# A change to a kernel

A Trainium2 kernel in raw Bass. Each change is traced through the code before it is run; then its result is given, and at the end why.

## The inputs

From the reference program:

~~~python
D_MODEL = 1024
BATCH = 1
SEQ = 1024
DEPTH = 1
DEC_BATCH = 8
DEC_SEQ = 8
PAST_LEN = 4096
PAGE_SIZE = 128
POOL_WINDOWS = (2, 4, 8, 16)
POOL_GROUPS = len(POOL_WINDOWS)
POOL_GROUP_DIM = D_MODEL // 8
POOL_DIM = POOL_GROUPS * POOL_GROUP_DIM
POOL_STATE = max(POOL_WINDOWS) - 1
N_HEADS = 8
QK_NOPE = 64
QK_ROPE = 32
QK_HEAD = QK_NOPE + QK_ROPE
V_HEAD = 64
Q_LORA = 384
KV_LORA = 256
ATTN_DIM = N_HEADS * V_HEAD
ROPE_THETA = 10000.0
SCALE = QK_HEAD ** -0.5
Q_BLOCK = 128
NEG = -1e30
N_BRANCH = 2
OFF_KV = Q_LORA
OFF_KR = OFF_KV + KV_LORA
OFF_POOL = OFF_KR + QK_ROPE
OFF_GATE = OFF_POOL + POOL_DIM
IN_COLS = OFF_GATE + N_BRANCH * D_MODEL
PEER_HEADS = 8
PEER_NKEYS = 128
PEER_EXPERTS = PEER_NKEYS * PEER_NKEYS
PEER_QDIM = 256
PEER_HALF = PEER_QDIM // 2
PEER_TOPK = 16
PEER_BLOCK = 128
EPS = 1e-6
kernel_name = 'pool_mla_peer_hybrid_step'
~~~

The reference program's inputs, by name, type and shape:

~~~text
x_prompt: float32 [1, 1024, 1024]
x_sample: float32 [8, 8, 1024]
cache_ckv: float32 [1, 320, 128, 256]
cache_krope: float32 [1, 320, 128, 32]
state_pool: float32 [1, 8, 15, 512]
page_table: int32 [8, 32]
norm1_w: float32 [1, 1024]
w_in: float32 [1, 1024, 3232]
q_lat_norm_w: float32 [1, 384]
w_q_up: float32 [1, 384, 8, 96]
kv_lat_norm_w: float32 [1, 256]
w_uk: float32 [1, 256, 8, 64]
w_uv: float32 [1, 256, 8, 64]
q_norm_w: float32 [1, 96]
k_norm_w: float32 [1, 96]
w_attn_br: float32 [1, 512, 1024]
pool_lin_w: float32 [1, 4, 128, 128]
pool_scale: float32 [1, 512]
w_pool_br: float32 [1, 512, 1024]
w_out: float32 [1, 1024, 1024]
norm2_w: float32 [1, 1024]
peer_w_q: float32 [1, 1024, 2048]
peer_keys: float32 [1, 8, 2, 128, 128]
peer_u: float32 [1, 16384, 1024]
peer_v: float32 [1, 16384, 1024]
~~~

## The kernel

This version passes the check below. Parts that the changes do not touch are left out, as marked.

~~~python
from contextlib import ExitStack
import concourse.bass as bass
from concourse import mybir
F32 = mybir.dt.float32
U32 = mybir.dt.uint32
I32 = mybir.dt.int32
ALU = mybir.AluOpType
ACT = mybir.ActivationFunctionType
AX = mybir.AxisListType.X
ds = bass.ds
D, SEQ, DB, DQ = 1024, 1024, 8, 8
P = 128
KD = D // P
NS = DB * DQ
TOK = SEQ + NS
PT = SEQ // P
H, DN, DR, DH = 8, 64, 32, 96
QL, KL = 384, 256
G, STATE = 4, 15
PAD = 16
PAGE, NPAGES, NPHYS = 128, 32, 320
GP = 4
NK, TOPK = 128, 16
# ... lines 24 to 26 left out
ROUTES = PT * H + H // 2
# ... lines 28 to 49 left out
def need(eng, sem, value):
    if value > 0:
        eng.wait_ge(sem, value)
# ... lines 53 to 58 left out
N_IDS = ROUTES * TOPK
# ... lines 60 to 65 left out
def build(nc, I, O):
    with ExitStack() as ctx:
        ar = Arena(ctx.enter_context(nc.sbuf_tensor("arena", [P, TOP], F32)))
        const = ctx.enter_context(nc.sbuf_tensor("const", [P, CONST_COLS], F32))
        C, col = {}, 0
        for name, w in CONSTS:
# ... lines 72 to 78 stand in the diff
        sem = lambda n: ctx.enter_context(nc.semaphore(n))
        ps = ctx.enter_context(nc.psum_tensor("ps", [P, 8, 512], F32))
        rt = Route(env, sem)
        ex = Experts(env, sem, ps, rt)
        groups, tile, base = [], 0, None
        for i, tiles in enumerate(GROUPS_OF):
            groups.append(paced(i, tile, tiles, base))
            base, tile = groups[-1].done_at + (2 if i else 0), tile + tiles
        assert ex.end + GROUP_WORDS <= HALO, (ex.end, HALO)
        pr = Prompt(env, ex.end, ex.spare, sem, ps, rt, ex, groups)
        pg = Pages(env, ex.end, sem, ps, base + 8)
        sm = Sample(env, pg.end, ex.end, sem, ps, pg, pr)
        assert sm.end <= HALO, (sm.end, HALO)
        assert sm.last_store() <= route_slot(PT * H)
        block = ctx.enter_context(nc.Block())
        after = groups[1:] + [None]
# ... lines 95 to 177 left out
    def after(self, name, more=0):
# ... lines 179 to 183 left out
        self.i, self.tile0, self.tiles, self.base = i, tile0, tiles, base
        self.T, self.first, self.last = tiles * P, i == 0, tile0 + tiles == PT
# ... lines 186 to 229 left out
        self.at, self.after = p.at, p.after
# ... lines 231 to 234 left out
class Prompt:
    def __init__(self, env, r0, extra, sem, ps, rt, ex, groups):
        self.nc, self.I, self.O, self.C, self.env, self.ps, self.rt, self.ex, self.groups = (
            env["nc"], env["I"], env["O"], env["C"], env, ps, rt, ex, groups)
# ... lines 239 to 242 left out
        def take(*dims):
            nonlocal w
            n = 1
            for d in dims:
                n *= d
            w += n
            return self.ar.at(w - n, P, *dims)
        self.wukT, self.qlat0, self.qrope0 = take(H, KL), take(2, H * NS), take(H * NS)
        self.us, self.uspart = take(G, DB * (STATE + DQ)), [take(DB, STATE + DQ) for _ in range(2)]
        self.rows, self.zls = take(KL + DR), take(G, NS)
# ... lines 253 to 256 left out
        (self.sq_done, self.ss_done, self.std_done, self.xn_done, self.chunk_done, self.chunk_out, self.lat_done, self.kr_out) = (
            sem("a_" + n) for n in ("sq_done", "ss_done", "std_done", "xn_done", "chunk_done", "chunk_out", "lat_done", "kr_out"))
# ... lines 259 to 262 left out
        self.v_stored, self.k_stored, self.out_stored = [sem(f"b_v_stored{s}") for s in range(2)], sem("b_k_stored"), sem("b_out_stored")
        self.kT_in, self.vv_in = [sem(f"c_kT_in{s}") for s in range(2)], sem("c_vv_in")
        (self.s_done, self.max_done, self.exp_done, self.t_done, self.t_out, self.pv_done, self.o_out, self.at_done, self.at_out) = (
            sem("c_" + n) for n in ("s", "max", "exp", "t", "t_out", "pv", "o_out", "at", "at_out"))
        self.m_in = [sem(f"e_m_in{s}") for s in range(2)]
        self.gate_done, self.branch_done, self.sig_done, self.mix_done = (sem("e_" + n) for n in ("gate", "branch", "sig", "mix"))
        self.wout_in, self.res_in = [sem(f"f_wout_in{s}") for s in range(3)], sem("f_res_in")
        (self.h_done, self.h_out, self.root2_done, self.xn2_done, self.tp_done, self.tp_out, self.rows_stored) = (
            sem("f_" + n) for n in ("h", "h_out", "root2", "xn2", "tp", "tp_out", "rows"))
        self.p_in = [sem(f"g_p_in{s}") for s in range(3)]
        self.q_done, self.q_out, self.k_done, self.k_out = (sem("g_" + n) for n in ("q", "q_out", "k", "k_out"))
        self.stored = [sem(f"g_stored{b}") for b in range(2)]
# ... lines 275 to 280 left out
    def buf(self, word, *dims, parts=P):
        return self.ar.at(self.r0 + word, parts, *dims)
# ... lines 283 to 318 left out
    def pr(self, s):
# ... lines 320 to 324 left out
    def attn(self, g):
        return self.buf(16960, g.tiles, 512)
    def attnT(self, g):
        return self.buf(18496, 4, g.T)
    def m_ring(self, s):
        return self.buf((3072, 9216)[s], 24, P)
    def sig(self, g, s):
        return self.buf(16960 + 768 * s, 2, g.T)
    def prod(self, g):
        return self.buf(6144, 2, g.T)
    def mixed(self, g):
        return self.buf(12288, KD, g.T)
    def w_out(self, k):
        return self.buf((6912, 7936, 3072, 4096, 5120, 0, 1024, 2048)[k], D)
    def x_row(self, t):
# ... lines 340 to 347 stand in the diff
        return self.buf((12288, 13440, 18496)[s], 9, P)
    def qb(self, g, s):
        return self.buf(14592 + 384 * s, g.T)
    def score_rows(self, g, s):
        return self.buf(9216 + 768 * s, g.tiles, 2, NK)
    def cols(self, g):
        return slice(g.col0, g.col0 + g.T)
# ... lines 355 to 373 left out
    def begin(self, main, g):
        sp = main.to(0 if g.first else self.groups[g.i - 1].at("s1"))
        I, cols = self.I, self.cols(g)
        if g.first:
            sp.dma_start(self.xnT(g)[:, :, 0:g.T], I["xT"][:, :, cols]).then_inc(self.x_in, 16)
# ... lines 379 to 385 stand in the diff
            self.load_item(sp, g, j)
        for s, name in enumerate(("cos", "sin")):
            sp.dma_start(self.tab(g, s)[:, 0:g.T], I[name][:, cols]).then_inc(self.tabs_in, 16)
            if g.first:
                sp.dma_start(self.tab(g, s)[:, g.T:], I[name][:, SEQ:SEQ + NS]).then_inc(self.tabs_in, 16)
        if g.first:
            sp.dma_start(self.spread[0:H], I["spread"]).then_inc(self.units_in, 16)
# ... lines 393 to 398 stand in the diff
        width = 1024 if j < 13 else 768 if j < 17 else 512
        sp.dma_start(self.slot(j % 3)[:, 0:width], src).then_inc(self.w_in[j % 3], 16)
# ... lines 401 to 405 left out
        sp = main.to(g.after("k3"))
        sp.wait_ge(self.up_done, 10 * g.i + 4)
        self.load_item(sp, g, 14)
    def keep(self, main, g):
        O, T = self.O, g.T
        sp = main.to(g.after("k3"))
# ... lines 412 to 414 left out
        sp.dma_start(O["kropeT"][:, self.cols(g)], self.krT(g)[0:DR, 0:T]).then_inc(self.out_stored, 16)
        if g.first:
            sp.dma_start(O["ckvT"][:, :, SEQ:SEQ + NS], self.cT(g)[:, :, T:]).then_inc(self.out_stored, 16)
            sp.dma_start(O["kropeT"][:, SEQ:SEQ + NS], self.krT(g)[0:DR, T:]).then_inc(self.out_stored, 16)
# ... lines 419 to 423 left out
        sp = main.to(g.after(f"v{g.tiles - 1}"))
        sp.wait_ge(self.v_done, g.tile0 + g.tiles)
        self.load_item(sp, g, 15)
        for s in range(6):
            sp = main.to(g.after(f"sk{s}", 1))
            sp.wait_ge(self.head_out, 12 * g.i + 1 + s)
            dst = self.env["kn_dram"][s * P:(s + 1) * P, self.cols(g)] if s < 4 else self.env["kr_dram"][(s - 4) * P:(s - 3) * P, self.cols(g)]
            sp.dma_start(dst, self.k_out6(g)[:, s, 0:g.T]).then_inc(self.k_stored, 16)
# ... lines 432 to 436 left out
        if g.first:
            sp.wait_ge(self.sample_out, 2)
            sp.dma_start(self.env["new_rows"], self.rows[0:NS]).then_inc(self.out_stored, 16)
        sp = main.to(g.after("q5"))
# ... lines 441 to 446 left out
    def load_key(self, sp, g, h):
        n, kT = (g.tile0 + g.tiles) * P, self.kT(h % 2)
        sp.dma_start(kT[0:DN, 0:n], self.env["kn_dram"][h * DN:(h + 1) * DN, 0:n]).then_inc(self.kT_in[h % 2], 16)
        sp.dma_start(kT[64:96, 0:n], self.env["kr_dram"][h * DR:(h + 1) * DR, 0:n]).then_inc(self.kT_in[h % 2], 16)
    def load_keys(self, main, g):
        sp = main.to(g.after("lin3", 1))
        tiles = g.tile0 + g.tiles
        sp.wait_ge(self.k_stored, 96 * (g.i + 1))
        sp.wait_ge(self.out_stored, self.outs_need(g) - (48 if g.first else 0))
# ... lines 456 to 471 left out
    def load_merge(self, main, g):
        I, last = self.I, len(g.units) - 1
        sp = main.to(g.after(f"a{last - 2}"))
        sp.wait_ge(self.s_done, g.unit0 + last + 1)
        sp.dma_start(self.m_ring(0), I["w_merge"][0]).then_inc(self.m_in[0], 16)
        sp = main.to(g.after("a_end"))
# ... lines 478 to 485 left out
        sp = main.to(g.after("branch6"))
# ... lines 487 to 489 left out
        sp = main.to(g.after("gate7"))
        sp.wait_ge(self.gate_done, KD * g.i + 8)
        for k in range(5, KD):
            sp.dma_start(self.w_out(k), I["w_out"][:, k, :]).then_inc(self.wout_in[2], 16)
        sp = main.to(g.after("branch7"))
# ... lines 495 to 501 stand in the diff
            tile = g.tile0 + t
            dst = slice(tile * P, (tile + 1) * P)
# ... lines 504 to 522 stand in the diff
        by_unit = self.env["s_dram"][0:PT * 8].rearrange("(t u) p c -> t u p c", u=8)
        for h in range(H):
            for s in range(2):
# ... lines 526 to 530 left out
            if g.first and h >= 4:
# ... lines 532 to 535 left out
            for j in range(4):
                dst = by_unit[g.tile0:g.tile0 + g.tiles, 4 * m + j, 32 * i:32 * i + 32, :].rearrange("t p c -> p t c")
                sp.dma_start(dst, self.score_rows(g, h % 2)[32 * j:32 * j + 32].rearrange("p t s k -> p t (s k)")).then_inc(self.stored[h % 2], 16)
            if h == 3:
                sp = main.to(g.after("s8", 1))
                for b in range(2):
                    sp.wait_ge(self.stored[b], 256 * g.i + 128)
        sp = main.to(g.after("s_end", 1))
        for b in range(2):
            sp.wait_ge(self.stored[b], 256 * (g.i + 1))
# ... lines 546 to 557 left out
    def pe_project(self, main, g):
# ... lines 559 to 567 left out
        for j in range(11):
# ... lines 569 to 572 left out
            if j == 7:
                pe = main.to(g.at("sum_kv"))
                pe.wait_ge(self.sq_done, 4 * i + 4)
                pe.wait_ge(self.std_done, 3 * i + 1)
# ... lines 577 to 584 left out
            for k in range(KD):
                pe = main.to(g.at(f"chunk{j}", k / KD))
                if j == 0:
                    pe.wait_ge(self.xn_done, KD * i + k + 1)
                last = t.matmul(bank, w[:, k, :], xnT[:, k, :], start=k == 0, stop=k == KD - 1)
            last.then_inc(self.chunk_done, 1)
    def pe_pick(self, pe, g, u):
# ... lines 592 to 594 left out
        if u in (0, 5):
            pe.wait_ge(self.std_done, 3 * i + (2 if u == 0 else 3))
        if u < 4:
            pick, rows = self.C["pick_pair"][:, 6 - 2 * u:14 - 2 * u], P
        elif u == 4:
            pick, rows = self.C["ones"][0:DR, 0:H], DR
        elif u < 9:
            pick, rows = self.C["pick_pair"][:, 6 - 2 * (u - 5):14 - 2 * (u - 5)], P
        else:
            pick, rows = self.C["pick_quad"][:, 4 - 4 * (u - 9):12 - 4 * (u - 9)], P
# ... lines 605 to 889 left out
    def act_heads(self, main, g):
        s, ps, i, N, T = self.nc.scalar, self.ps, g.i, g.N, g.T
        sq, raw = self.sq(g), self.raw(g)
        def square(act, u, src, rows=P):
# ... lines 894 to 918 left out
        for u in range(4):
# ... lines 920 to 924 left out
            s.activation(raw[:, u, :], bank, ACT.Copy).then_inc(self.up_out, 1)
# ... lines 926 to 931 left out
        s.activation(self.rr(g, 0)[0:H], ps[0:H, 4, 0:N], ACT.Sqrt, bias=self.C["eps"][0:H], scale=1.0 / DH).then_inc(self.root_done, 1)
        for c in range(G):
# ... lines 934 to 937 left out
            s.activation(self.zl(g)[:, c, :], ps[:, 2 + c % 2, 0:N], ACT.Copy, scale=self.C["half_scale"][:, c:c + 1]).then_inc(self.zl_done, 1)
        if g.first:
            s.drain()
            s.activation(self.zls, self.zl(g)[:, :, T:], ACT.Copy).then_inc(self.sample_out, 1)
# ... lines 942 to 949 left out
    def act_attention(self, main, g):
        s, ps, i = self.nc.scalar, self.ps, g.i
        st, n = self.stats(), len(g.units)
        def exps(u):
# ... lines 954 to 959 left out
            s.activation(self.pr(u % 2)[:, 0:width], S[:, 0:width], ACT.Exp, bias=st[:, u % 2:u % 2 + 1],
                         accum_out=st[:, 4 + u % 4:5 + u % 4]).then_inc(self.exp_done, 1)
        def copied(u, part):
# ... lines 963 to 966 left out
            s.activation(self.prT()[:, lo:hi], ps[:, 6, 0:hi - lo], ACT.Copy).then_inc(self.t_out, 1)
# ... lines 968 to 979 left out
        for q in range(g.tiles):
            act = main.to(g.after(f"at{q}"))
            act.wait_ge(self.at_done, g.tile0 + q + 1)
            s.activation(self.attnT(g)[:, :, q * P:(q + 1) * P], ps[:, 2 + q % 2, :].rearrange("p (k t) -> p k t", k=4), ACT.Copy,
                         scale=0.5).then_inc(self.at_out, 1)
    def act_merge(self, main, g):
        s, ps, i, T = self.nc.scalar, self.ps, g.i, g.T
        for d in range(KD):
# ... lines 988 to 991 left out
            s.activation(self.sig(g, d % 2), ps[:, B:B + 2, 0:T], ACT.Tanh, scale=0.5).then_inc(self.sig_done, 1)
    def act_out(self, main, g):
        s, ps, st = self.nc.scalar, self.ps, self.stats()
        for q in range(g.tiles):
            act, tile = main.to(g.after("out7", q)), g.tile0 + q
# ... lines 997 to 1003 stand in the diff
            s.activation(self.xn2T(g)[:, :, q * P:(q + 1) * P], ps[:, 2 + 2 * q:4 + 2 * q, :].rearrange("p a (b c) -> p (a b) c", b=4),
                         ACT.Copy).then_inc(self.tp_out, 1)
    def act_scores(self, main, g):
        s, ps, i, T = self.nc.scalar, self.ps, g.i, g.T
        for j in range(2 * H):
            n = 16 * i + j
            if g.first and j >= 10 and j % 2 == 0:
# ... lines 1011 to 1015 left out
            s.activation(self.qb(g, j % 2), ps[:, 2 + j % 2, 0:T], ACT.Copy).then_inc(self.q_out, 1)
# ... lines 1017 to 1030 left out
    def dve_project(self, main, g):
# ... lines 1032 to 1040 left out
        dve.wait_ge(self.std_done, 3 * i + 1)
        v.reciprocal(self.rr(g, 0), self.rr(g, 0))
        v.drain()
        for k in range(KD):
            if k == 4:
                dve = main.to(g.after("sum_x", 2))
            v.scalar_tensor_tensor(out=xnT[:, k, :], in0=xnT[:, k, :], scalar=self.C["w1"][:, k:k + 1], in1=self.rr(g, 0), op0=mul,
                                   op1=mul).then_inc(self.xn_done, 1)
        dve = main.to(g.after("chunk5"))
        dve.wait_ge(self.std_done, 3 * i + 2)
# ... lines 1051 to 1056 left out
        dve.wait_ge(self.std_done, 3 * i + 3)
# ... lines 1058 to 1066 left out
    def dve_heads(self, main, g):
# ... lines 1068 to 1089 left out
        for s in range(6):
# ... lines 1091 to 1094 left out
            if s < 4:
                dve.wait_ge(self.up_out, 8 * i + 5 + s)
                for e in range(2):
                    rows = slice(64 * e, 64 * e + 64)
                    last = v.scalar_tensor_tensor(out=qT[0:DN, 2 * s + e, :], in0=raw[rows, s, :], scalar=wqk[rows, 0:1], in1=bank[rows], op0=mul, op1=mul)
            else:
                for e in range(4):
                    rows = slice(32 * e, 32 * e + 32)
# ... lines 1103 to 1105 left out
    def windows(self, main, g):
        v, i, T, uP, us4, C = self.nc.vector, g.i, g.T, self.uP(g), self.us4, self.C
        dve = main.to(g.at("q0"))
        dve.wait_ge(self.chunk_out, 9 * i + 9)
        dve.wait_ge(self.v_stored[1], self.v_need(1, g.tile0 + g.tiles))
# ... lines 1111 to 1119 left out
        for c in range(G):
            dve = main.to(g.at(f"q{c}"))
            src, ssrc = uP[:, c, 0:PAD + T], us4[c]
            for lv in range(c + 1):
                lo, sh = (2 << lv) - 1, 1 << lv
                dst, sdst = self.part(step % 2)[:, 0:PAD + T], self.uspart[step % 2]
# ... lines 1126 to 1142 left out
    def dve_attention(self, main, g):
        v, ps, st, n = self.nc.vector, self.ps, self.stats(), len(g.units)
        def maxima(u):
# ... lines 1146 to 1150 left out
            v.tensor_reduce(out=st[:, u % 2:u % 2 + 1], in_=S[:, 0:width], axis=AX, op=ALU.max, negate=True).then_inc(self.max_done, 1)
        def finished(u):
# ... lines 1153 to 1156 left out
            v.tensor_scalar(self.attn(g)[:, q, h * DN:(h + 1) * DN], ps[:, 7, 0:DN], st[:, 2 + u % 2:3 + u % 2], None, ALU.mult).then_inc(self.o_out, 1)
# ... lines 1158 to 1173 left out
    def dve_merge(self, main, g):
        v, ps, i, T = self.nc.vector, self.ps, g.i, g.T
        prod, mixed = self.prod(g), self.mixed(g)
        for d in range(KD):
# ... lines 1178 to 1180 left out
            v.scalar_tensor_tensor(out=prod, in0=self.sig(g, d % 2), scalar=1.0, in1=ps[:, 6:8, 0:T], op0=ALU.add, op1=ALU.mult)
            v.drain()
            v.tensor_tensor(mixed[:, d, :], prod[:, 0, :], prod[:, 1, :], ALU.add).then_inc(self.mix_done, 1)
    def dve_out(self, main, g):
        v, ps, st = self.nc.vector, self.ps, self.stats()
        for q in range(g.tiles):
# ... lines 1187 to 1202 stand in the diff
            n, h = 16 * i + j, j // 2
            if g.first and j >= 10 and j % 2 == 0:
                self.rt.find(main.to(0), h - 5)
# ... lines 1206 to 1212 stand in the diff
def by_batch(ap, h):
    return ap.rearrange("p (b h q) -> p h b q", b=DB, h=H)[:, h, :, :]
class Route:
    def __init__(self, env, sem):
        self.nc, self.C, self.ids, self.gates, ar = env["nc"], env["C"], env["ids"], env["gates"], env["ar"]
        w = ROUTE_AT
        def take(*dims):
            nonlocal w
            n = 1
            for d in dims:
                n *= d
            w += n
            return ar.at(w - n, P, *dims)
        self.s, self.s2 = take(2, NK), take(2, NK)
# ... lines 1227 to 1229 left out
        self.e2, self.ef, self.ex = take(2, TOPK), take(TOPK), take(TOPK)
# ... lines 1231 to 1233 left out
        self.s_in, self.s_used, self.b_done, self.e_done, self.done = (sem("h_" + n) for n in ("s_in", "s_used", "best", "exp", "done"))
# ... lines 1235 to 1237 left out
    def softmax(self, act, u):
        act.wait_ge(self.b_done, u + 1)
        need(act, self.done, u)
        self.nc.scalar.activation(self.ex, self.best, ACT.Exp, bias=self.negb, accum_out=self.sm).then_inc(self.e_done, 1)
# ... lines 1242 to 1281 left out
    def experts(self, dve, u):
# ... lines 1283 to 1302 left out
        v.tensor_scalar(self.gates[:, u * TOPK:(u + 1) * TOPK], self.ex, self.sm, None, ALU.mult)
        v.drain().then_inc(self.done, 1)
class Experts:
    XBUF = 5
    def __init__(self, env, sem, ps, rt):
        self.nc, self.I, self.O, self.C, self.env, self.rt, ar = env["nc"], env["I"], env["O"], env["C"], env, rt, env["ar"]
        self.ids, self.gates = env["ids"], env["gates"]
        w = XREP
        def take(*dims):
            nonlocal w
            n = 1
            for d in dims:
                n *= d
# ... lines 1316 to 1333 stand in the diff
        for q in range(NU):
            at[q % self.width(q)] += 1
            self.v_count.append(at[q % self.width(q)])
# ... lines 1337 to 1339 left out
    def width(k):
        return 4 if k < PT * 128 else 2
# ... lines 1342 to 1353 left out
    def pool(self, pool):
        for k in range(SLOTS):
            if k < NU:
# ... lines 1357 to 1359 left out
                need(pool, self.u_used, k - RING + 1)
# ... lines 1361 to 1368 left out
            yield
    def sync(self, sp):
        self.rt.load(sp, 4)
# ... lines 1372 to 1393 stand in the diff
            sp.dma_start(self.O["y_prompt"][t * P:t * P + P, :], self.h[t % 2]).then_inc(self.stored[t % 2], 16)
        else:
            sp.dma_start(self.O["y_sample"], self.h[t % 2][0:NS, :]).then_inc(self.stored[t % 2], 16)
    def tensor(self, pe):
        for k in range(SLOTS):
            q = k - LAG
            if q >= 0 and (q + 1) % self.width(q) == 0:
                t, r, w = q // 128, q % 128, self.width(q)
                q0 = q - w + 1
                last = r == (127 if t < PT else 63)
                pe.wait_ge(self.diag_done, q // 16 + 1)
                if r == w - 1:
                    need(pe, self.collected, t)
# ... lines 1407 to 1411 left out
                                                   self.v_ring[:, (q0 + j) % RING, n * 512:(n + 1) * 512], start=r == w - 1, stop=last)
                        if n:
                            mm.then_inc(self.v_used[j], 1)
# ... lines 1415 to 1426 stand in the diff
        for k in range(SLOTS):
            if k == 6:
                self.rt.softmax(act, 4)
            if k < NU:
                u, s = divmod(k, TOPK)
                if s == 15 and u + 5 < ROUTES:
                    self.rt.softmax(act, u + 5)
                if s == 15:
                    act.wait_ge(self.act_in, u + 1)
                    self.nc.scalar.activation(self.th, self.th, ACT.Tanh, scale=0.7978845608028654).then_inc(self.tanh_done, 1)
            t = (k + 24) // 128
            if 1 <= t <= PT:
                for j, ahead in enumerate((24, 12, 8, 4)):
# ... lines 1440 to 1445 stand in the diff
        if t and k % 128 < 16 and s == 0:
            dve.wait_ge(self.x_set, jg - 3)
        if k == 0:
            dve.wait_ge(self.x0_in, 256)
        dve.wait_ge(self.u_in[k % RING], 16 * (k // RING + 1))
        u = self.u_ring[:, k % RING, :]
        self.nc.vector.tensor_tensor_reduce(out=u, in0=u, in1=self.xrep[jg % self.XBUF], scale=1.0, scalar=0.0, op0=ALU.mult, op1=ALU.add,
                                            accum_out=self.a[:, k // 16 % 2, k % 16:k % 16 + 1]).then_inc(self.u_used, 1)
    def gelu_in(self, c):
# ... lines 1455 to 1458 left out
        v.tensor_tensor(self.a2, a, a, ALU.mult)
# ... lines 1460 to 1466 left out
    def diagonals(self, dve, c):
# ... lines 1468 to 1472 left out
        if c >= DIAGS:
            q = 16 * (c - DIAGS) + 16
            w0 = self.width(q - 16)
            for j in range(w0):
                dve.wait_ge(self.v_used[j], self.v_count[q - w0 + j])
        v.tensor_tensor(self.diag[:, c % DIAGS, :, :].rearrange("p (s j) e -> p s j e", j=w),
                        self.C["stack"].unsqueeze(1).unsqueeze(1).to_broadcast([P, 16 // w, w, 32]),
                        self.wt.rearrange("p (j s) -> p s j", j=w).unsqueeze(3).to_broadcast([P, 16 // w, w, 32]), ALU.mult).then_inc(self.diag_done, 1)
    def collect(self, dve, t):
        w, rows = (4, P) if t < PT else (2, NS)
        for j in range(w):
            dve.wait_ge(self.v_used[j], self.tile_counts[t][j])
        dve.wait_ge(self.h_in[t % 2], 16 * (t // 2 + 1))
        h = self.h[t % 2][0:rows, :]
        self.nc.vector.tensor_tensor(h, h, self.acc[0:rows].rearrange("p a b -> p (a b)"), ALU.add).then_inc(self.collected, 1)
    def vector(self, dve):
        rt = self.rt
        rt.find(dve, 3)
        for k in range(SLOTS):
# ... lines 1492 to 1500 left out
            if u + 5 < ROUTES:
# ... lines 1502 to 1507 left out
                if s == 15:
                    rt.experts(dve, u + 5)
# ... lines 1510 to 1515 stand in the diff
    PPB = NPAGES + 1
    def __init__(self, env, w, sem, ps, first):
        self.nc, self.I, self.C, self.env, self.first, ar = env["nc"], env["I"], env["C"], env, first, env["ar"]
        def take(parts, *dims):
            nonlocal w
            n = 1
            for d in dims:
                n *= d
            w += n
            return ar.at(w - n, parts, *dims)
        self.pages, self.new_page, self.wuk = [take(P, GP, PGW) for _ in range(3)], take(P, PGW), take(P, 2, 512)
        self.cTp, self.sqp = take(P, 2, KL + P), take(P, 2, 512)
        self.krsq, self.sskr, self.ssn, self.rk = take(P, GP + 1, DR), take(P, GP + 1), take(P, GP + 1, H), take(P, GP + 1, H)
        self.scs, self.pmax = [take(P, GP + 1, NS) for _ in range(2)], take(P, NS)
# ... lines 1530 to 1535 left out
        self.latT = take(P, 2, H * NS)
# ... lines 1537 to 1539 left out
        s0 = (GP + 1) * NS
        self.maxT, self.spread = [sp[0:NS, s0:s0 + P] for sp in self.small_ps], [sp[:, s0 + P:s0 + P + NS] for sp in self.small_ps]
        assert s0 + P + NS <= 512
        self.loaded, self.new_in, self.zeroed = sem("d_loaded"), sem("d_new_in"), sem("d_zeroed")
        self.page_in = [sem(f"d_page_in{par}") for par in range(3)]
        (self.t_done, self.t_out, self.key_done, self.s_done, self.ksq_done, self.ks_done, self.kr_sq, self.norm_in, self.norm_root,
         self.scaled, self.pm_done, self.pmT_done, self.m_done, self.corr_done, self.mb_done, self.shift_done, self.exp_done,
         self.pv_done, self.acc_out, self.lat_done, self.latT_done, self.latT_out) = (sem("d_" + n) for n in (
# ... lines 1548 to 1559 left out
    def load_rope(self, sp, b, done):
        for j in range(GP):
            sp.dma_start(self.qropes[b % 2][j * DR:(j + 1) * DR, j, :], self.env["qrs_dram"][:, b * NS:(b + 1) * NS]).then_inc(done, 16)
    def load_new(self, sp, b):
        need(sp, self.pv_done, b * GROUPS)
        rows = self.env["new_rows"]
        sp.dma_start(self.new_page[0:DQ, 1:PGW], rows[b * DQ:b * DQ + DQ, :]).then_inc(self.new_in, 16)
# ... lines 1567 to 1575 left out
        sp = main.to(self.first - 6)
# ... lines 1577 to 1587 left out
    def clear(self, main, prompt):
        g, pool = self.nc.gpsimd, main.to(self.first - 6)
        pool.wait_ge(prompt.k_out, 16 * len(GROUPS_OF))
        for b in range(2):
            pool.wait_ge(prompt.stored[b], 256 * len(GROUPS_OF))
# ... lines 1593 to 1657 left out
        last = DB * GROUPS
# ... lines 1659 to 1683 left out
        last = s.activation(self.cTp[:, j % 2, 0:wide], self.tp[:, 0:wide], ACT.Copy)
# ... lines 1685 to 1706 left out
        self.nc.scalar.activation(self.corr, self.m, ACT.Exp, bias=self.negm).then_inc(self.corr_done, 1)
# ... lines 1708 to 1711 left out
    def copy_result(self, act, b):
        act.wait_ge(self.latT_done, b + 1)
        for k in range(2):
            dst = self.latT[:, k, :].rearrange("p (h t) -> p h t", h=H)[:, :, b * DQ:b * DQ + DQ]
# ... lines 1716 to 1718 left out
        last = DB * GROUPS
# ... lines 1720 to 1755 left out
    def scale(self, dve, n, at, gi):
# ... lines 1757 to 1763 left out
        v.tensor_tensor(sc[:, 0:n, :].rearrange("p a (h q) -> p (a h) q", h=H),
                        self.small_ps[gi % 2][:, 0:n * NS].rearrange("p (a q) -> p a q", q=DQ), rkb, ALU.mult).then_inc(self.scaled, 1)
# ... lines 1766 to 1792 left out
    def divide(self, dve, b):
# ... lines 1794 to 1797 left out
        v.tensor_scalar(self.lat, self.acc[:, 1:KL + 1], self.rl, None, ALU.mult).then_inc(self.lat_done, 1)
# ... lines 1799 to 1804 left out
        last = DB * GROUPS
# ... lines 1806 to 1824 left out
class Sample:
    def __init__(self, env, w, over, sem, ps, pg, pr):
        self.nc, self.I, self.C, self.env, self.pg, ar = env["nc"], env["I"], env["C"], env, pg, env["ar"]
        def take(*dims):
            nonlocal w
            n = 1
            for d in dims:
                n *= d
            w += n
            return ar.at(w - n, P, *dims)
        self.wout = take(KD, D)
        first = w - KD * D
        self.ring = [ar.at(first + s * 24 * P, P, 24, P) for s in range(2)]
        self.xnT, self.zls = take(KD, NS), take(G, NS)
        self.mixed, self.sig, self.prod = take(KD, NS), take(2, 2 * NS), take(2, 2 * NS)
# ... lines 1840 to 1850 stand in the diff
        self.res_in, self.p_in = sem("s_res_in"), [sem(f"s_p_in{s}") for s in range(2)]
        (self.uv_done, self.at_out, self.h_done, self.h_out, self.std_done, self.xn_done, self.t_done, self.t_out) = (
             sem("s_" + n) for n in ("uv", "at_out", "h", "h_out", "std", "xn", "t", "t_out"))
        n = len(GROUPS_OF)
# ... lines 1855 to 1861 stand in the diff
        env = self.env
        sp = main.to(self.AT - 12)
        sp.dma_start(self.xnT, env["xns_dram"]).then_inc(self.x_in, 16)
        sp.dma_start(self.zls, env["zls_dram"]).then_inc(self.x_in, 16)
        for s in range(2):
            sp.dma_start(self.ring[s], self.I["w_merge"][s]).then_inc(self.w_in[s], 16)
        sp = main.to(self.AT)
# ... lines 1869 to 1875 stand in the diff
            sp = main.to(self.AT + 4 + 4 * (d - 1))
            sp.wait_ge(self.branch_done, self.m0 + d - 1)
            sp.dma_start(self.ring[d % 2], self.I["w_merge"][d]).then_inc(self.w_in[d % 2], 16)
        sp = main.to(self.AT + 6 + 4 * KD - 4)
        sp.wait_ge(self.branch_done, self.m0 + KD)
        sp.dma_start(self.wout, self.I["w_out"]).then_inc(self.wout_in, 16)
# ... lines 1882 to 1889 stand in the diff
                for s in range(2):
                    sp.wait_ge(self.k_done, self.s0 + 2 * h + s + 1)
                    sp.dma_start(self.pring[s], self.I["w_peer"][2 * h + 2 + s]).then_inc(self.p_in[s], 16)
            sp.wait_ge(self.k_out, self.s0 + h + 1)
# ... lines 1894 to 1900 stand in the diff
        t, ps = self.nc.tensor, self.ps
        pe = main.to(self.AT + 1)
        pe.wait_ge(self.uv_in, 16)
        pe.wait_ge(self.pg.latT_out, DB)
        for h in range(H):
            o = (h % 2) * DN
            for k in range(2):
                last = t.matmul(ps[o:o + DN, 6, h // 2 * NS:(h // 2 + 1) * NS], self.wuv[:, k, h * DN:(h + 1) * DN], self.latT[:, k, h * NS:(h + 1) * NS],
# ... lines 1909 to 1912 left out
        for d in range(KD):
            pe = main.to(self.AT + 4 + 4 * d)
            ring, bank, branch = self.ring[d % 2], ps[:, 6 + d % 2, :], ps[:, 2 + d % 2, :]
            pe.wait_ge(self.w_in[d % 2], self.w0 + 16 * (d // 2 + 1))
            if d >= 2:
                pe.wait_ge(self.mix_done, self.m0 + d - 1)
# ... lines 1919 to 1929 left out
        pe.wait_ge(self.mix_done, self.m0 + KD)
# ... lines 1931 to 1935 left out
        pe.wait_ge(self.xn_done, 1)
# ... lines 1937 to 1940 left out
        for h in range(H):
            for s in range(2):
                pe = main.to(self.AT + 24 + 4 * KD + 4 * h + 2 * s)
                pe.wait_ge(self.p_in[s], 16 * (h + 1))
                if h:
                    pe.wait_ge(self.q_out, self.s0 + 2 * h + s - 1)
# ... lines 1947 to 1950 left out
                pe.wait_ge(self.q_out, self.s0 + 2 * h + s + 1)
                if h >= 2:
                    pe.wait_ge(self.k_out, self.s0 + h - 1)
                t.matmul(ps[0:NS, 2 + h % 2, s * P:(s + 1) * P], self.qb[:, s, :], self.pring[s][:, 8, :], start=True, stop=True).then_inc(self.k_done, 1)
    def scalar(self, main):
# ... lines 1956 to 1958 left out
        s.activation(self.attnT, ps[:, 6, 0:4 * NS].rearrange("p (a b) -> p a b", a=4), ACT.Copy, scale=0.5).then_inc(self.at_out, 1)
        for d in range(KD):
            act = main.to(self.AT + 4 + 4 * d + 2)
            act.wait_ge(self.gate_done, self.m0 + d + 1)
            if d >= 2:
                act.wait_ge(self.mix_done, self.m0 + d - 1)
            s.activation(self.sig[:, d % 2, :], ps[:, 6 + d % 2, 0:2 * NS], ACT.Tanh, scale=0.5).then_inc(self.sig_done, 1)
        act = main.to(self.AT + 6 + 4 * KD + 8)
# ... lines 1967 to 1973 stand in the diff
        for h in range(H):
            for i in range(2):
                act = main.to(self.AT + 24 + 4 * KD + 4 * h + 2 * i + 1)
                act.wait_ge(self.q_done, self.s0 + 2 * h + i + 1)
                if h:
                    act.wait_ge(self.k_done, self.s0 + 2 * h + i - 1)
                s.activation(self.qb[:, i, :], ps[:, 6 + i, 0:NS], ACT.Copy).then_inc(self.q_out, 1)
    def vector(self, main):
        v, ps = self.nc.vector, self.ps
        for d in range(KD):
            dve = main.to(self.AT + 4 + 4 * d + 4)
            dve.wait_ge(self.sig_done, self.m0 + d + 1)
            dve.wait_ge(self.branch_done, self.m0 + d + 1)
            v.scalar_tensor_tensor(out=self.prod[:, d % 2, :], in0=self.sig[:, d % 2, :], scalar=1.0, in1=ps[:, 2 + d % 2, 0:2 * NS], op0=ALU.add, op1=ALU.mult)
            v.drain()
# ... lines 1989 to 2002 stand in the diff
            if h >= 2:
                dve.wait_ge(self.stored[h % 2], self.stored0 + 32 * (h // 2))
            v.tensor_copy(self.out[0:NS, h % 2, :], ps[0:NS, 2 + h % 2, 0:2 * P]).then_inc(self.k_out, 1)
_OUTS = {"y_prompt": (SEQ, D), "y_sample": (NS, D), "ckvT": (P, 2, TOK), "kropeT": (DR, TOK),
# ... lines 2007 to 2090 left out
~~~

## The check

Each version is built for the chip and then run in the instruction-level simulator with its race detector on. The run must end, and the outputs must be finite and agree with the reference within bounds. A version can fail by a data race, a semaphore race, a deadlock, NaN or inf, wrong values, a read of memory that it has not written, or a refusal by the build. The simulator fills memory that was never written with NaN and refuses most reads of bytes that still belong to an earlier tile.

## Change 1, to the kernel above

~~~diff
--- before.py
+++ after.py
@@ -72,7 +72,7 @@
             C[name] = const[:, col:col + w]
             col += w
         env = dict(nc=nc, I=I, O=O, ar=ar, C=C, const=const, ids=ar.at(LATE, P, N_IDS).bitcast(U32), gates=ar.at(LATE + N_IDS, P, N_IDS))
-        for name, shape in (("new_rows", [NS, KL + DR]), ("s_dram", [ROUTES, P, 2 * NK]), ("h_dram", [TOK, D]), ("xn2_dram", [TOK, D]),
+        for name, shape in (("new_rows", [NS, KL + DR]), ("s_dram", [ROUTES, P, 2 * NK]), ("h_dram", [TOK, D]),
                             ("xns_dram", [P, KD, NS]), ("zls_dram", [P, G, NS]), ("qls_dram", [P, 2, H * NS]), ("qrs_dram", [DR, H * NS]),
                             ("kn_dram", [H * DN, SEQ]), ("kr_dram", [H * DR, SEQ]), ("vv_dram", [SEQ, H * DN])):
             env[name] = nc.dram_tensor(name, shape, F32, kind="Internal").ap()
@@ -340,8 +340,6 @@
         return self.buf(9216 + D * t, D)
     def xn2(self, t):
         return self.buf(15424 + D * t, D)
-    def norm2(self):
-        return self.buf(18496, D)
     def xn2T(self, g):
         return self.buf(3072, KD, g.T)
     def p_ring(self, s):
@@ -379,7 +377,9 @@
             sp.dma_start(self.xnT(g)[:, :, g.T:], I["xT"][:, :, SEQ:SEQ + NS]).then_inc(self.x_in, 16)
             sp.dma_start(self.env["const"][:, 0:CONST_COLS], I["consts"]).then_inc(self.consts_in, 16)
         else:
-            sp.wait_ge(self.rows_stored, 32 * g.tile0)
+            sp.wait_ge(self.rows_stored, 16 * g.tile0)
+            if g.i == 1:
+                sp.wait_ge(self.ex.x0_in, 256)
             sp.wait_ge(self.tp_done, g.tile0)
             sp.dma_start(self.xnT(g), I["xT"][:, :, cols]).then_inc(self.x_in, 16)
         for j in range(3):
@@ -393,6 +393,7 @@
             for c in range(G):
                 sp.dma_start(self.us4[c][:, :, 0:STATE], I["stateT"][:, c, :, :]).then_inc(self.state_in, 16)
             sp.dma_start(self.wukT[0:DN], I["w_ukT"]).then_inc(self.ukT_in, 16)
+            sp.dma_start(self.ex.w2, I["norm2"]).then_inc(self.ex.w2_in, 16)
     def load_item(self, sp, g, j):
         I = self.I
         src = (I["w_front"][j] if j < 11 else I["w_uk"] if j == 11 else I["w_uv"] if j == 12 else I["w_qu"][j - 13] if j < 17 else I["pool_lin"])
@@ -495,7 +496,6 @@
         sp.wait_ge(self.branch_done, KD * g.i + 8)
         for t in range(g.tiles):
             sp.dma_start(self.x_row(t), I["x_tok"][(g.tile0 + t) * P:(g.tile0 + t + 1) * P, :]).then_inc(self.res_in, 16)
-        sp.dma_start(self.norm2(), I["norm2"]).then_inc(self.res_in, 16)
     def keep_rows(self, main, g):
         env = self.env
         for t in range(g.tiles):
@@ -504,19 +504,18 @@
             sp = main.to(g.at(f"tp{t}"))
             sp.wait_ge(self.h_out, tile + 1)
             sp.dma_start(env["h_dram"][dst, :], self.x_row(t)).then_inc(self.rows_stored, 16)
-            sp.wait_ge(self.xn2_done, tile + 1)
-            sp.dma_start(env["xn2_dram"][dst, :], self.xn2(t)).then_inc(self.rows_stored, 16)
             if t == 0:
                 sp.wait_ge(self.h_done, g.tile0 + g.tiles)
                 for j in range(2):
                     self.load_peer(sp, g, j)
         self.load_peer(sp, g, 2)
         sp = main.to(g.at("s0"))
-        sp.wait_ge(self.rows_stored, 32 * (g.tile0 + g.tiles))
+        sp.wait_ge(self.rows_stored, 16 * (g.tile0 + g.tiles))
         if g.first:
+            sp.wait_ge(self.xn2_done, 1)
             for j in range(4):
                 for i in range(4):
-                    sp.dma_start(self.ex.xrep[j][32 * i:32 * i + 32, :], env["xn2_dram"][32 * j:32 * j + 32, :]).then_inc(self.ex.x0_in, 16)
+                    sp.dma_start(self.ex.xrep[j][32 * i:32 * i + 32, :], self.xn2(0)[32 * j:32 * j + 32, :]).then_inc(self.ex.x0_in, 16)
     def load_peer(self, sp, g, j):
         sp.dma_start(self.p_ring(j % 3), self.I["w_peer"][j]).then_inc(self.p_in[j % 3], 16)
     def keep_scores(self, main, g):
@@ -997,7 +996,7 @@
             act.wait_ge(self.h_out, tile + 1)
             s.activation(self.xn2(q), self.x_row(q), ACT.Square, accum_out=st[:, 8 + q:9 + q])
             s.drain()
-            s.activation(st[:, 12 + q:13 + q], st[:, 8 + q:9 + q], ACT.Sqrt, bias=self.C["eps"], scale=1.0 / D).then_inc(self.root2_done, 1)
+            s.activation(self.ex.rinv[:, tile:tile + 1], st[:, 8 + q:9 + q], ACT.Sqrt, bias=self.C["eps"], scale=1.0 / D).then_inc(self.root2_done, 1)
         for q in range(g.tiles):
             act, tile = main.to(g.after(f"tp{q}")), g.tile0 + q
             act.wait_ge(self.tp_done, tile + 1)
@@ -1187,16 +1186,18 @@
             dve, tile = main.to(g.after("out7", q)), g.tile0 + q
             dve.wait_ge(self.h_done, tile + 1)
             if q == 0:
-                dve.wait_ge(self.res_in, 16 * (g.tile0 + g.tiles + g.i + 1))
+                dve.wait_ge(self.res_in, 16 * (g.tile0 + g.tiles))
+                if g.first:
+                    dve.wait_ge(self.ex.w2_in, 16)
             y = self.x_row(q)
             v.tensor_tensor(y, y, ps[:, 2 + 2 * q:4 + 2 * q, :].rearrange("p a b -> p (a b)"), ALU.add).then_inc(self.h_out, 1)
         for q in range(g.tiles):
             dve, tile = main.to(g.at(f"tp{q}")), g.tile0 + q
             dve.wait_ge(self.root2_done, tile + 1)
-            r = st[:, 12 + q:13 + q]
+            r = self.ex.rinv[:, tile:tile + 1]
             v.reciprocal(r, r)
             v.drain()
-            v.scalar_tensor_tensor(out=self.xn2(q), in0=self.x_row(q), scalar=r, in1=self.norm2(), op0=ALU.mult, op1=ALU.mult).then_inc(self.xn2_done, 1)
+            v.scalar_tensor_tensor(out=self.xn2(q), in0=self.x_row(q), scalar=r, in1=self.ex.w2, op0=ALU.mult, op1=ALU.mult).then_inc(self.xn2_done, 1)
     def dve_scores(self, main, g):
         v, ps, i = self.nc.vector, self.ps, g.i
         for j in range(2 * H):
@@ -1206,7 +1207,7 @@
             dve = main.to(g.after(f"s{j + 1}" if j + 1 < 2 * H else "s_end"))
             dve.wait_ge(self.k_done, n + 1)
             if j == 0:
-                dve.wait_ge(self.rows_stored, 32 * (g.tile0 + g.tiles))
+                dve.wait_ge(self.rows_stored, 16 * (g.tile0 + g.tiles))
             if j % 2 == 0 and (g.i or h >= 2):
                 dve.wait_ge(self.stored[h % 2], 256 * g.i + 64 * (h // 2))
             v.tensor_copy(self.score_rows(g, h % 2)[:, :, j % 2, :], ps[:, 4 + j % 2, 0:g.T].rearrange("p (t k) -> p t k", t=g.tiles)).then_inc(self.k_out, 1)
@@ -1316,18 +1317,18 @@
             w += n
             return ar.at(w - n, P, *dims)
         self.xrep = [take(D) for _ in range(self.XBUF)]
-        self.xt = take(D)
+        self.w2 = take(D)
         self.u_ring = take(RING, D)
         self.spare = w
         self.v_ring = take(RING, D)
         self.diag = take(DIAGS, 16, 32)
         self.h = [take(D) for _ in range(2)]
-        self.a, self.a2, self.th, self.wt = take(2, 16), take(16), take(16), take(16)
+        self.a, self.a2, self.th, self.wt, self.rinv = take(2, 16), take(16), take(16), take(16), take(PT + 1)
         self.end = w
         self.acc = ps[:, 0:2, :]
         self.u_in, self.v_in = [sem(f"i_u_in{j}") for j in range(RING)], [sem(f"i_v_in{j}") for j in range(RING)]
         self.u_used, self.v_used = sem("i_u_used"), [sem(f"i_v_used{j}") for j in range(4)]
-        self.x0_in, self.xt_in, self.x_set, self.h_in = sem("i_x0_in"), sem("i_xt_in"), sem("i_x_set"), [sem(f"i_h_in{b}") for b in range(2)]
+        self.x0_in, self.w2_in, self.x_one, self.x_set, self.h_in = sem("i_x0_in"), sem("i_w2_in"), sem("i_x_one"), sem("i_x_set"), [sem(f"i_h_in{b}") for b in range(2)]
         self.act_in, self.tanh_done, self.diag_done, self.collected = (sem("i_" + n) for n in ("act_in", "tanh", "diag", "collected"))
         self.stored = [sem(f"i_stored{b}") for b in range(2)]
         self.v_count, at, self.tile_counts = [], [0] * 4, []
@@ -1372,22 +1373,22 @@
         for k in range(SLOTS):
             if k < NU and k % TOPK == 4 and 5 <= k // TOPK + 5 < ROUTES:
                 self.rt.load(sp, k // TOPK + 5)
+            if k == 0:
+                self.load_rows(sp, 0)
             t, r = divmod(k, 128)
             if r == 80 and t < PT:
-                rows = P if t + 1 < PT else NS
-                need(sp, self.x_set, 4 * t)
-                sp.dma_start(self.xt[0:rows], self.env["xn2_dram"][(t + 1) * P:(t + 1) * P + rows, :]).then_inc(self.xt_in, 16)
+                self.load_rows(sp, t + 1)
             t, r = divmod(k - LAG, 128)
-            if 0 <= t <= PT and r == 40:
-                rows = P if t < PT else NS
-                need(sp, self.stored[t % 2], 16 * (t // 2))
-                sp.dma_start(self.h[t % 2][0:rows, :], self.env["h_dram"][t * P:t * P + rows, :]).then_inc(self.h_in[t % 2], 16)
             if 1 <= t <= PT and r == 10:
                 self.store(sp, t - 1)
             yield
         self.store(sp, PT)
         for b in range(2):
             sp.wait_ge(self.stored[b], 16 * ((PT + 2 - b) // 2))
+    def load_rows(self, sp, t):
+        rows = P if t < PT else NS
+        need(sp, self.stored[t % 2], 16 * (t // 2))
+        sp.dma_start(self.h[t % 2][0:rows, :], self.env["h_dram"][t * P:t * P + rows, :]).then_inc(self.h_in[t % 2], 16)
     def store(self, sp, t):
         sp.wait_ge(self.collected, t + 1)
         if t < PT:
@@ -1415,12 +1416,10 @@
             yield
     def replicate(self, act, jg):
         t, j = divmod(jg, 4)
-        act.wait_ge(self.xt_in, 16 * t)
-        if jg >= self.XBUF:
-            t0, j0 = divmod(jg - self.XBUF, 4)
-            act.wait_ge(self.u_used, 128 * t0 + 112 + 4 * j0 + 4)
-        for i in range(4):
-            last = self.nc.scalar.activation(self.xrep[jg % self.XBUF][32 * i:32 * i + 32, :], self.xt[32 * j:32 * j + 32, :], ACT.Copy)
+        act.wait_ge(self.x_one, jg - 3)
+        x = self.xrep[jg % self.XBUF]
+        for i in range(1, 4):
+            last = self.nc.scalar.activation(x[32 * i:32 * i + 32, :], x[0:32, :], ACT.Copy)
         last.then_inc(self.x_set, 1)
     def scalar(self, act):
         self.rt.softmax(act, 3)
@@ -1440,6 +1439,12 @@
                     if k == 128 * t - ahead and j < (4 if t < PT else 2):
                         self.replicate(act, 4 * t + j)
             yield
+    def normalise(self, dve, jg):
+        t, j = divmod(jg, 4)
+        dve.wait_ge(self.h_in[t % 2], 16 * (t // 2 + 1))
+        rows = slice(32 * j, 32 * j + 32)
+        self.nc.vector.scalar_tensor_tensor(out=self.xrep[jg % self.XBUF][0:32, :], in0=self.h[t % 2][rows, :], scalar=self.rinv[rows, t:t + 1],
+                                            in1=self.w2[rows, :], op0=ALU.mult, op1=ALU.mult).then_inc(self.x_one, 1)
     def dot(self, dve, k):
         t, m, j, s = self.place(k)
         jg = 4 * t + j
@@ -1510,6 +1515,11 @@
             t, r = divmod(k - LAG, 128)
             if 1 <= t <= PT and r == 2:
                 self.collect(dve, t - 1)
+            t = (k + 24) // 128
+            if 1 <= t <= PT:
+                for j, ahead in enumerate((24, 12, 8, 4)):
+                    if k == 128 * t - ahead and j < (4 if t < PT else 2):
+                        self.normalise(dve, 4 * t + j)
             yield
         self.collect(dve, PT)
 class Pages:
@@ -1840,11 +1850,11 @@
         self.attnT, self.st = take(4, NS), take(2)
         self.end = w
         w = over
-        self.wuv, self.x, self.w2, self.xn = take(2, 512), take(D), take(D), take(D)
+        self.wuv, self.x, self.xn = take(2, 512), take(D), take(D)
         self.pring = [take(9, P) for _ in range(2)]
         self.xn2T, self.qb, self.out = take(KD, NS), take(2, NS), take(2, 2 * NK)
         assert w <= pg.over, (w, pg.over)
-        self.latT = pg.latT
+        self.latT, self.w2, self.r = pg.latT, pr.ex.w2, pr.ex.rinv[0:NS, PT:PT + 1]
         self.AT = pg.group(DB * GROUPS + 1)[5] + 6
         self.ps = ps
         self.uv_in, self.x_in, self.wout_in = sem("s_uv_in"), sem("s_x_in"), sem("s_wout_in")
@@ -1855,7 +1865,7 @@
         self.gate_done, self.branch_done, self.sig_done, self.mix_done, self.w_in = pr.gate_done, pr.branch_done, pr.sig_done, pr.mix_done, pr.m_in
         self.q_done, self.q_out, self.k_done, self.k_out = pr.q_done, pr.q_out, pr.k_done, pr.k_out
         self.stored, self.rows_stored = pr.stored, pr.rows_stored
-        self.m0, self.w0, self.s0, self.stored0, self.rows0 = KD * n, 64 * n, 16 * n, 256 * n, 32 * PT
+        self.m0, self.w0, self.s0, self.stored0, self.rows0 = KD * n, 64 * n, 16 * n, 256 * n, 16 * PT
     def last_store(self):
         return self.AT + 24 + 4 * KD + 4 * H + 1
     def sync(self, main):
@@ -1869,7 +1879,6 @@
         sp.wait_ge(self.pg.latT_out, DB)
         sp.dma_start(self.wuv, self.I["w_uv"]).then_inc(self.uv_in, 16)
         sp.dma_start(self.x[0:NS], self.I["x_tok"][SEQ:SEQ + NS, :]).then_inc(self.res_in, 16)
-        sp.dma_start(self.w2, self.I["norm2"]).then_inc(self.res_in, 16)
         for s in range(2):
             sp.dma_start(self.pring[s], self.I["w_peer"][s]).then_inc(self.p_in[s], 16)
         for d in range(2, KD):
@@ -1882,8 +1891,6 @@
         sp = main.to(self.AT + 6 + 4 * KD + 12)
         sp.wait_ge(self.h_out, 1)
         sp.dma_start(env["h_dram"][SEQ:SEQ + NS, :], self.x[0:NS]).then_inc(self.rows_stored, 16)
-        sp.wait_ge(self.xn_done, 1)
-        sp.dma_start(env["xn2_dram"][SEQ:SEQ + NS, :], self.xn[0:NS]).then_inc(self.rows_stored, 16)
         for h in range(H):
             sp = main.to(self.AT + 24 + 4 * KD + 4 * h + 4)
             if h + 1 < H:
@@ -1894,7 +1901,7 @@
             i, m = h % 4, h // 4
             for j in range(2):
                 sp.dma_start(env["s_dram"][PT * 8 + 2 * m + j, 32 * i:32 * i + 32, :], self.out[32 * j:32 * j + 32, h % 2, :]).then_inc(self.stored[h % 2], 16)
-        sp.wait_ge(self.rows_stored, self.rows0 + 32)
+        sp.wait_ge(self.rows_stored, self.rows0 + 16)
         for b in range(2):
             sp.wait_ge(self.stored[b], self.stored0 + H // 2 * 32)
     def tensor(self, main):
@@ -1967,7 +1974,7 @@
         act.wait_ge(self.h_out, 1)
         s.activation(self.xn[0:NS], self.x[0:NS], ACT.Square, accum_out=self.st[0:NS, 0:1])
         s.drain()
-        s.activation(self.st[0:NS, 1:2], self.st[0:NS, 0:1], ACT.Sqrt, bias=self.C["eps"][0:NS], scale=1.0 / D).then_inc(self.std_done, 1)
+        s.activation(self.r, self.st[0:NS, 0:1], ACT.Sqrt, bias=self.C["eps"][0:NS], scale=1.0 / D).then_inc(self.std_done, 1)
         act = main.to(self.AT + 6 + 4 * KD + 15)
         act.wait_ge(self.t_done, 1)
         s.activation(self.xn2T.rearrange("p a b -> p (a b)"), ps[:, 4, :], ACT.Copy).then_inc(self.t_out, 1)
@@ -1989,14 +1996,14 @@
             v.tensor_tensor(self.mixed[:, d, :], self.prod[:, d % 2, 0:NS], self.prod[:, d % 2, NS:2 * NS], ALU.add).then_inc(self.mix_done, 1)
         dve = main.to(self.AT + 6 + 4 * KD + 7)
         dve.wait_ge(self.h_done, 1)
-        dve.wait_ge(self.res_in, 32)
+        dve.wait_ge(self.res_in, 16)
         x = self.x[0:NS]
         v.tensor_tensor(x, x, ps[0:NS, 2:4, :].rearrange("p a b -> p (a b)"), ALU.add).then_inc(self.h_out, 1)
         dve = main.to(self.AT + 6 + 4 * KD + 10)
         dve.wait_ge(self.std_done, 1)
-        v.reciprocal(self.st[0:NS, 1:2], self.st[0:NS, 1:2])
-        v.drain()
-        v.scalar_tensor_tensor(out=self.xn[0:NS], in0=x, scalar=self.st[0:NS, 1:2], in1=self.w2[0:NS], op0=ALU.mult, op1=ALU.mult).then_inc(self.xn_done, 1)
+        v.reciprocal(self.r, self.r)
+        v.drain()
+        v.scalar_tensor_tensor(out=self.xn[0:NS], in0=x, scalar=self.r, in1=self.w2[0:NS], op0=ALU.mult, op1=ALU.mult).then_inc(self.xn_done, 1)
         for h in range(H):
             dve = main.to(self.AT + 24 + 4 * KD + 4 * h + 4)
             dve.wait_ge(self.k_done, self.s0 + 2 * h + 2)
~~~

### Trace

1. The diff, in order.
- `xn2_dram` and `norm2()` go.
- `begin`: `rows_stored` threshold 32 to 16 per tile; group 1 also waits `x0_in` 256; a new load of `ex.w2` increments `w2_in`.
- The `norm2` load on `res_in` goes.
- `keep_rows`: no `xn2_dram` store; `xrep[0..3]` filled from SBUF `xn2(0)` after `xn2_done` 1.
- `act_out`, `dve_out`: the root goes to `ex.rinv[:, tile]`; `res_in` counts change; `w2_in` wait in the first group.
- `dve_scores`: `rows_stored` threshold halved.
- `Experts`: `xt` becomes `w2`; `rinv` takes 9 words; `x_one` and `w2_in` are new.
- `sync`: `load_rows` of `h` at k=0 and at r=80.
- `replicate` copies rows 0:32 to the other three quadrants; `normalise` on DVE writes rows 0:32.
- `Sample`: `w2` and `r` come from `ex`; thresholds shrink; `xn2_dram` store goes.

2. Counters. `rows_stored` now gets one 16 per tile from `h_dram` stores. After tile0+tiles tiles the total is 16*(tile0+tiles), as waited in `keep_rows` and `dve_scores`; `begin` waits 16*tile0. Sample uses `rows0 = 16 * PT` = 128 and waits 144 after its one store. `res_in` gets 16 per tile, so 16*(tile0+tiles) is the full sum. Sample's own `s_res_in` gets one load, 16. Every threshold is a full total, which the Trainium skill on DMA requires (an intermediate count says nothing about which bytes landed).

3. `w2`: who writes it? One DMA in the first group's `begin`, from `I["norm2"]`, which formerly filled a [P, D] buffer too. The first DVE reader is `dve_out` of group 0, after `w2_in` 16. Later readers (`normalise`, Sample) are on DVE, behind that wait. The printed writer of those words, the `xt` load, is removed. `spare = w` still stands after `u_ring`, so storage starting at `ex.spare` does not reach it.

4. `rinv`: can a column be read before it is written? ACT writes column `tile` and increments `root2_done`; DVE waits, takes the reciprocal, drains, then uses it. `normalise(4t)` is on DVE in slot 128t-24. The former `xt` load for tile t stood at slot 128(t-1)+80 and had to follow that tile's `tp`, so the reciprocal is earlier in DVE order. For t=8, Sample writes rows 0:64, and `j < 2` reads rows 0:64 only. The columns differ between tiles, so ACT and DVE do not share bytes. Closed.

5. `xn2(0)` as a DMA source. It occupies words 15424 to 16448. SP waits `xn2_done` 1, the increment for tile 0. During the score phase `qb(1)` starts at 14976 and, with T of 384 (the 384 spacing), ends at 15360; `score_rows` ends at 10752; `p_ring(2)` starts at 18496. Nothing printed writes the source. Group 1 could overwrite it, but its `begin` waits `x0_in` 256, which is 16 DMAs times 16, before the first load. Other engines' group-1 work starts from those loads.

6. Waits lost with the removed store. SP no longer waits `xn2_done` for every tile before `load_peer(sp, g, 2)`. `p_ring(2)` at 18496 used to alias `norm2()`, whose reader needed that wait; that buffer is gone. It also aliases `attnT`, but SP already passed `branch_done` of KD*i+8. `p_ring(0)` and `(1)` alias `mixed`, and `h_done` is still waited. `begin` keeps `tp_done`, so every transpose, and the `xn2` write it reads, is finished.

7. `xrep` slot reuse, since `replicate` dropped its `u_used` wait. `normalise(jg)` writes slot jg%5, last read by dots of jg-5. For jg=9 (t=2, j=1): jg-5=4 (t=1, j=0), the old threshold was 128+116=244 dots; `normalise` stands in slot 256-12=244, after dots 0..243 on the same engine. For j=2, 248 dots against slot 248; for j=3, 252 against 252. For j=0 (jg=8), the old user is jg=3, finished at 128 against slot 232. For the last tile, jg=32 and 33 follow the same arithmetic. The Trainium skill on VectorE's and ScalarE's queues gives strict FIFO, so program order covers this write after read, and the ACT copies wait `x_one`, raised behind those dots.

8. Could DVE overwrite rows 0:32 while ACT still copies from them? The dots of group jg wait `x_set` >= jg-3 before reading, so by jg+5 DVE has seen those copies finish. `x_one` is 1 after jg=4, 2 after jg=5, and jg-3 in general, matching `replicate`. In the first tile the slots come from DMA, covered by `x0_in` at k=0; slot 4 is new at jg=4.

9. `load_rows` order. For t=2, SP at k=208 waits `stored[0]` 16, incremented by `store(0)`. That store stands at k=LAG+138 on the same SP queue. If LAG+10 were at or above 80, SP would wait on a store it had not yet issued. LAG's definition is left out. `diagonals` follow one 16-slot chunk, and PE's first trip needs `diag_done` 1; a LAG of a few tens fits both, and 70 would be needed for a hang. DVE's `collect(0)` at LAG+130 also falls before `normalise(8)` at 232. No printed line makes a cycle.

10. `h` lifetimes. `normalise` of tile t reads `h[t%2]` by k=128t-4; `collect(t)` adds into it at LAG+128(t+1)+2 on the same engine. The next load of that half waits for `stored`. `h_in` thresholds 16*(t//2+1) match one load per tile. At k=0, `h[0]` could overlie group 0's scratch from `ex.spare`: the printed takes sum to 2048+1024+512+736+368+288+256=5232 words, and `v_ring` of RING*1024 stands in between. RING is left out; at 6 or more the overlap ends within `v_ring`. Tile 0's `h_dram` is behind the `rows_stored` wait at `s0`, ahead of slot 0.

11. Operands. In `normalise`, `in0`, `in1` and the scalar all start at partition 32j, so the two SBUF inputs share a quadrant, which the Trainium skill on VectorE asks for; the output at partition 0 differs only in output. The product is h*rinv*w2, the same as `dve_out`. ACT copies at quadrant starts are as in the old `replicate`.

12. Sample and space. Dropping `w2` moves `pring` down 1024 words inside a range Sample already overlaid, and SP has waited `latT_out` DB. `rinv` adds 9 words to `ex.end`, which the `HALO` asserts cover; the totals cannot be formed from the printed lines.

13. Forecast. Nothing found fails on any schedule. The riskiest new access is the write of `xrep` rows 0:32 without `u_used`; the slots 128t-12, -8 and -4, behind the dots on one FIFO, close it. Remaining doubt sits in LAG, RING and the slack under `HALO`. The version should pass.

Verdict before the run: it passes the check (chance of passing: 77 in 100).

### Result

The version failed with a data race.

~~~text
RaceCondition: Single-core race (core 0)
WRITE(arena) without proper synchronization with prior op READ(arena) which is DVE instruction #989, but this WRITE is only synchronized with DVE instructions through #987.
Prior Instruction I-29954 : DVE TENSOR_TENSOR_REDUCE wait:S[i_u_in3]>=240 out=[dt.float32@arena_set+9216:[[52400, 128], [1, 1024]], dt.float32@arena_set+26131:[[52400, 128], [1, 1]]] in=[dt.float32@arena_set+9216:[[52400, 128], [1, 1024]], dt.float32@arena_set:[[52400, 128], [1, 1024]], 0, 1] isa_opcode=174 verify=True op_name=TENSOR_TENSOR_REDUCE rd1_en=True subdim=0 shape=CustomDveShape.TTSS imm2=0.0 row=1 perf_max=0 stateful=False 
Current Instruction I-29958 : DVE TensorScalarPtr wait:S[i_h_in1]>=16 out=[dt.float32@arena_set:[[52400, 32], [1, 1024]]] in=[dt.float32@arena_set+1701888:[[52400, 32], [1, 1024]], dt.float32@arena_set+1702993:[[52400, 32], [1, 1]], dt.float32@arena_set+1681920:[[52400, 32], [1, 1024]]] op0=AluOpType.mult reverse0=False op1=AluOpType.mult reverse1=False apply_transpose=False is_tensor_scalar_addr=False is_scalar_tensor_tensor=True is_tensor_tensor_scan=False negate_second_output=False  update:S[i_x_one]++1
~~~

## Trying a fix

The message names a write after read on DVE. Instruction #989 reads `xrep[0]` at arena offset 0; its wait `i_u_in3>=240` and accumulator column 3 fit dot 115, likely with RING 8. The current write is `normalise(5)`: it waits `i_h_in1>=16`, so t=1, its inputs start at partition 32, so j=1, and 5 % 5 = 0. It is ordered only behind #987. `replicate` used to wait `u_used` 112+4 = 116 here; the change removed that wait and relied on DVE program order, as step 7 did, but issue order does not show that the read has finished. A repair must supply a wait for that count or an explicit drain before the write. Placed in `normalise`, it comes before DVE's write of rows 0:32, and ACT's writes of rows 32:128 follow through `x_one`; placed in `replicate` it would come too late. The same slip recurs at every jg from 5 on.

~~~diff
--- before.py
+++ after.py
@@ -1442,4 +1442,7 @@
     def normalise(self, dve, jg):
         t, j = divmod(jg, 4)
+        if jg >= self.XBUF:
+            t0, j0 = divmod(jg - self.XBUF, 4)
+            dve.wait_ge(self.u_used, 128 * t0 + 112 + 4 * j0 + 4)
         dve.wait_ge(self.h_in[t % 2], 16 * (t // 2 + 1))
         rows = slice(32 * j, 32 * j + 32)
~~~

The wait covers the last dot of group jg-5. For j of 1, 2 and 3 it equals the slot number, 128t-12, -8 and -4, so the needed dots are already issued and DVE cannot wait on itself; j=0 has more room. A dot that `u_used` does not count is ordered behind the counted ones. `collect` follows the normalising reads through `diag_done` and `v_used`. Remaining doubt is a hidden fault later on, such as LAG against `load_rows` or Sample's moved buffers. Chance of passing: 86 in 100.

The patched version passed the check.

The run confirms that the restored wait on `u_used` removes the race and that nothing else fails; the patched version was not run on a chip. It cures the reported fault and keeps the whole change. "The same slip recurs at every jg from 5 on" is too wide. For j=0 there is room (at jg=8 the needed count is 128 at slot 232), and the `u_in` waits, behind Pool's `u_used`, likely order that write already. RING 8 was a marked guess.

## Why change 1 failed

The rule that decides the case is the message's own: a DVE write counts as ordered only behind the instructions it is synchronised with, and a place further back on DVE's queue does not supply that. Before the change, ACT made this write, and `act.wait_ge(self.u_used, ...)` in `replicate` held it behind the dots.

On a chip, the skill's VectorE model probably holds this write: its first input starts in quadrant 1, the preceding dots' in quadrant 0, and a held instruction waits for every earlier one. So likely only the checker objects; the chip was not run.

The trace in hindsight. Step 7 reached the right place and closed it wrongly: "strict FIFO, so program order covers this write after read". It took issue order on one queue as showing that the read had finished before the write. Its last clause, that the ACT copies are covered because `x_one` is "raised behind those dots", does not fall with it: that increment is on the later DVE write itself. The printed code gives reason for doubt, though its cases are reads after writes: `v.reciprocal(r, r)` is followed by `v.drain()` before the next DVE use, and `prod` is drained before it is summed. The Trainium skill on VectorE adds that a next instruction that is not held starts earlier.

Step 7's arithmetic is right (244 against 244, 248 against 248), but those equalities show zero slack and should have raised the question. It also began at jg=9, skipping the first reuse, jg=5 at 116 against 116, where the message falls.

Step 13 repeated the FIFO closure. Step 11 noted the differing start partitions without applying the hold rule, the one point that bears on the chip.

To carry over. When a change moves a buffer's overwrite onto its last reader's engine and drops the semaphore wait, look for a drain or wait between that reader and the write. In this check, DVE queue order alone did not order the write after the read.
